# A change to a kernel

A Trainium2 kernel in Tile. Each change is traced through the code before it is run; then its result is given, and at the end why.

## The inputs

From the reference program:

~~~python
D_MODEL = 1024
BATCH = 1
SEQ = 512
DEPTH = 2
GROUP_W = D_MODEL // 2
HEAD_DIM = 64
N_HEADS = GROUP_W // HEAD_DIM
D_MIX = 3 * GROUP_W
NORM_EPS = 1e-6
DECAY_LORA = 64
ICL_LORA = 64
RWKV_IN = 3 * GROUP_W + DECAY_LORA + ICL_LORA
GN_EPS = 64e-5
CONV_W = 4
LRU_C = 8.0
Q_LORA = D_MODEL // 4
KV_LORA = D_MODEL // 8
QK_NOPE = 64
QK_ROPE = 32
V_DIM = HEAD_DIM
ROPE_BASE = 10000.0
Q_BLOCK = 128
SPLITS = (RWKV_IN, GROUP_W, GROUP_W, GROUP_W, Q_LORA, KV_LORA, QK_ROPE, GROUP_W)
D_IN = RWKV_IN + GROUP_W + GROUP_W + GROUP_W + Q_LORA + KV_LORA + QK_ROPE + GROUP_W
kernel_name = "hybrid_rwkv7_rglru_mla_heads"
~~~

The reference program's inputs, by name, type and shape:

~~~text
x: float32 [1, 512, 1024]
ln_g: float32 [2, 1024]
w_in: float32 [2, 1024, 4128]
rwkv_mu: float32 [2, 1664]
rwkv_w0: float32 [2, 512]
rwkv_w2: float32 [2, 64, 512]
rwkv_a0: float32 [2, 512]
rwkv_a2: float32 [2, 64, 512]
rwkv_k_k: float32 [2, 512]
rwkv_k_a: float32 [2, 512]
rwkv_r_k: float32 [2, 8, 64]
rwkv_lnx_g: float32 [2, 512]
rwkv_lnx_b: float32 [2, 512]
lru_conv_w: float32 [2, 4, 512]
lru_conv_b: float32 [2, 512]
lru_ga_w: float32 [2, 8, 64, 64]
lru_ga_b: float32 [2, 512]
lru_gx_w: float32 [2, 8, 64, 64]
lru_gx_b: float32 [2, 512]
lru_lam: float32 [2, 512]
lru_out_g: float32 [2, 512]
mla_q_norm_g: float32 [2, 256]
mla_w_uq: float32 [2, 256, 768]
mla_kv_norm_g: float32 [2, 128]
mla_w_ukv: float32 [2, 128, 1024]
mla_out_g: float32 [2, 512]
w_out: float32 [2, 1536, 1024]
final_g: float32 [1024]
~~~

## The kernel

This version passes the check below. Parts that the changes do not touch are left out, as marked.

~~~python
from contextlib import ExitStack
import concourse.bass as bass
import concourse.tile as tile
from concourse import mybir
from concourse._compat import with_exitstack
F32 = mybir.dt.float32
F32R = mybir.dt.float32r
BF16 = mybir.dt.bfloat16
I32 = mybir.dt.int32
AF = mybir.ActivationFunctionType
ALU = mybir.AluOpType
AX = mybir.AxisListType
PSUM = bass.MemoryType.PSUM
T = 512
D = 1024
DEPTH = 2
NH = 8
EPS = 1e-6
GN_EPS = 64e-5
LAT = 416
NEG = -1e30
EH = 0.6065306597126334
_VEC = [
    ("mu", 13), ("w0", 4), ("a0", 4), ("k_k", 4), ("k_a", 4), ("r_k", 4), ("lnx_g", 4), ("lnx_b", 4),
    ("cw", 16), ("cb", 4), ("ga_b", 4), ("gx_b", 4), ("lam", 4), ("out_g", 4), ("mla_g", 4), ("qn_g", 2), ("kvn_g", 1), ("ln_g", 8),
]
VO = {}
_o = 0
for _n, _c in _VEC:
    VO[_n] = _o
    _o += _c
NV = _o
_CST = [("ident", 128), ("amask", 128), ("cen", 128)]
CO = {}
_o = 0
for _n, _c in _CST:
    CO[_n] = (_o, _o + _c)
    _o += _c
NCST = _o
@with_exitstack
def body(ctx, tc, x, wc, wl, wo, w2a2, gagx, wuq, wukv, vec, ln_g, fin_g, cst, out, depth=DEPTH):
    nc = tc.nc
    V, A, G = nc.vector, nc.scalar, nc.gpsimd
    P1 = ctx.enter_context(tc.tile_pool(name="p1", bufs=1))
    SB = ctx.enter_context(tc.tile_pool(name="sb", bufs=1))
    PS = ctx.enter_context(tc.tile_pool(name="ps", bufs=1, space=PSUM))
    DR = ctx.enter_context(tc.tile_pool(name="dr", bufs=1, space=bass.MemoryType.DRAM))
    cnt = [0]
    QS, QH = "sssssussussu", "sssus,ssssu,uuu,u sssus,ssssu,uuu,u sssus,ssssu,uuu,u u,uuu,uu,uuuuuuuu"
    BN = (2, 2, 0, 0)
    ORD1 = "M0 L0 L1 C0 M1 C1 P0 L2 O0 M2 U1 O1 C2 U2 P1 L3 M3 C3 U0 P2 O2"
    ORD2 = "G0 U3 G1 P3 G2 Z0 Z1 O3 G3 X0 f4 Z2 f0 f1 J0 f2 J1 K0 f3 V0 K1 V1 f5 V2 V3"
    ORD3 = "B0 H0 H1 H2 H3 A3 H4 H5 H6 H7 N0 A2 B1 g0 g1 R0 t0 t6 t1 t2 t4 Y0 t5 t3 t7 T0 g2 g3 T1"
    LO = "0ig12uw3yvcm"
    Q1 = "aoooottttaaaooookvvqvkqvkqkqqqqq"
    WA, WB, WC, WD = 4, 2, 2, 5
    def tl(tag, shape, dt=F32, bufs=1):
        cnt[0] += 1
        return SB.tile(list(shape), dt, tag=tag, name=f"{tag}_{cnt[0]}", bufs=bufs)
    def g2(shape=(128, 512)):
        return tl("g2", shape, F32, bufs=11)
    def c2(shape=(128, 512), dt=F32):
        return tl("c2", shape, dt, bufs=7)
    def c4(shape, dt=F32):
        return tl("c4", shape, dt, bufs=10)
    def c8(shape):
        return tl("c8", shape, F32, bufs=1)
    def am(shape):
        return tl("am", shape, F32, bufs=2)
    def sm(shape):
        return tl("sm", shape, F32, bufs=24)
    def ps(shape=(128, 512)):
        cnt[0] += 1
        return PS.tile(list(shape), F32, tag="ps", name=f"ps_{cnt[0]}", bufs=2)
    def ck(shape=(128, 512)):
        cnt[0] += 1
        return PS.tile(list(shape), F32, tag="ck", name=f"ck_{cnt[0]}", bufs=2)
    def acc(shape=(128, 512)):
        cnt[0] += 1
        return PS.tile(list(shape), F32, tag="acc", name=f"acc_{cnt[0]}", bufs=4)
    def spill():
        cnt[0] += 1
        return DR.tile([128, 512], F32, name=f"dr_{cnt[0]}")
    last = [None]
    cur = [None]
    SETS = {"S": "sigmoid_and_others", "E": "natural_log_exp_and_others", "Q": "sqrt_and_others"}
    NOSYNC = mybir.DependencyInfo(mybir.DependencyClass.NoSync, mybir.DependencyReason.DATA)
    def chained(ins):
        ins = getattr(ins, "ins", ins)
        if last[0] is not None:
            tc.add_manual_dep(ins, last[0].name, NOSYNC, reason="table order")
        last[0] = ins
    PE = nc.tensor
    def act(out, in_, func, **kw):
        st = {AF.Sigmoid: "S", AF.Tanh: "S", AF.Sqrt: "Q"}.get(func, "E")
        if cur[0] != st:
            chained(A.preload_act_table_set(SETS[st]))
            cur[0] = st
        chained(A.activation(out=out, in_=in_, func=func, **kw))
    def copy(out, in_, **kw):
        i = A.activation(out=out, in_=in_, func=AF.Copy, **kw)
        return getattr(i, "ins", i)
    C = P1.tile([128, NCST], F32, name="C")
    xv = x.rearrange("(n p) d -> p n d", p=128)
    hsrc = {(tt, n): xv[:, tt, n * 512:(n + 1) * 512] for tt in range(4) for n in range(2)}
    h, hss, hg, xn = {}, {}, {}, {}
    def norm_gains(g):
        gb = c4([128, D])
        nc.sync.dma_start(out=gb, in_=g.partition_broadcast(128))
        return gb
    def x_load(tt):
        h[tt] = c4([128, D])
        for n in range(2):
            nc.sync.dma_start(out=h[tt][:, n * 512:(n + 1) * 512], in_=hsrc[tt, n])
    vecs = P1.tile([128, DEPTH, NV], F32, name="vecs")
    cmk = g2([128, 2, 128])
    raws, gb0 = {}, c4([128, D])
    def raw_weights(j, hf):
        raws[j, hf] = tl("wr", [128, 512], F32, bufs=3)
        nc.sync.dma_start(out=raws[j, hf], in_=wc[0, j, :, 4 * hf:4 * hf + 4, :].rearrange("p k c -> p (k c)"))
    loads = {
        "i": lambda: nc.sync.dma_start(out=C[:, 0:128], in_=cst[:, 0:128]),
        "v": lambda: nc.sync.dma_start(out=vecs, in_=vec),
        "c": lambda: nc.sync.dma_start(out=C[:, 128:NCST], in_=cst[:, 128:NCST]),
        "g": lambda: nc.sync.dma_start(out=gb0, in_=ln_g[0].partition_broadcast(128)),
        "m": lambda: nc.sync.dma_start(out=cmk, in_=cst[:, NCST + 1280:NCST + 1536].rearrange("p (a b) -> p a b", a=2)),
        "u": lambda: raw_weights(12, 0),
        "w": lambda: raw_weights(12, 1),
        "y": lambda: raw_weights(0, 0),
    }
    for t in LO:
        x_load(int(t)) if t.isdigit() else loads[t]()
    def cc(n):
        return C[:, CO[n][0]:CO[n][1]]
    ident, amask, cen = cc("ident"), cc("amask"), cc("cen")
    bones = P1.tile([128, 128], F32R, name="bones")
    cmask = P1.tile([128, 128], F32, name="cmask")
    ones2 = P1.tile([128, 2], F32, name="ones2")
    G.memset(ones2, 1.0)
    smask = P1.tile([128, 8, 64], F32, name="smask")
    G.memset(smask, 1.0)
    G.memset(smask[:, :, 0:1], 0.0)
    omu = P1.tile([128, DEPTH, 13], F32, name="omu")
    def rsqrt(ms, shape, tag=None):
        y, t = [tl(tag, shape, bufs=2) if tag else sm(shape) for _ in range(2)]
        V.tensor_scalar(out=y.bitcast(I32), in0=ms.bitcast(I32), scalar1=1, scalar2=None, op0=ALU.logical_shift_right)
        V.tensor_scalar(out=y.bitcast(I32), in0=y.bitcast(I32), scalar1=-1.0, scalar2=float(0x5F3759DF), op0=ALU.mult, op1=ALU.add)
        for _ in range(3):
            V.tensor_tensor(out=t, in0=y, in1=y, op=ALU.mult)
            V.scalar_tensor_tensor(out=t, in0=t, scalar=-0.5, in1=ms, op0=ALU.mult, op1=ALU.mult)
            V.scalar_tensor_tensor(out=y, in0=t, scalar=1.5, in1=y, op0=ALU.add, op1=ALU.mult)
        return y
    def f(ap):
        return ap.bitcast(F32)
    def split(src, H, L, eng_l=None):
        copy(H, src)
        return (eng_l or V).tensor_tensor(out=L, in0=src, in1=f(H), op=ALU.subtract)
    behind, hc = [], {}
    wn = [0]
    wmod = [4]
    def weights(src, n=512, raw=None):
        if raw is None:
            raw = tl("wr", [128, n], F32, bufs=3)
            nc.sync.dma_start(out=raw, in_=src)
        H = tl("wH", [128, n], F32R, bufs=4)
        L = tl("wL", [128, n], F32R, bufs=4)
        wn[0] += 1
        i = copy(H, raw)
        if behind:
            tc.add_manual_dep(i, behind.pop(0).name, NOSYNC, reason="issue order")
        (V if wn[0] % wmod[0] == 0 else G).tensor_tensor(out=L, in0=raw, in1=f(H), op=ALU.subtract)
        return H, L
    def mm3(o, a, b, start, stop):
        PE.matmul(o, a[0], b[0], start=start, stop=False)
        PE.matmul(o, a[0], b[1], start=False, stop=False)
        PE.matmul(o, a[1], b[0], start=False, stop=stop)
    def h_half(tt, n):
        if n == 0:
            hss[tt] = sm([128, 2])
        junk = g2()
        A.activation(out=junk, in_=h[tt][:, n * 512:(n + 1) * 512], func=AF.Square, scale=1.0 / 32.0, accum_out=hss[tt][:, n:n + 1])
    def h_rstd(tt):
        ms = sm([128, 1])
        V.scalar_tensor_tensor(out=ms, in0=hss[tt][:, 0:1], scalar=EPS, in1=hss[tt][:, 1:2], op0=ALU.add, op1=ALU.add)
        return rsqrt_ln(ms, [128, 1])
    def rsqrt_ln(ms, shape):
        y, t = sm(shape), sm(shape)
        act(y, ms, AF.Ln)
        act(y, y, AF.Exp, scale=-0.5)
        V.tensor_tensor(out=t, in0=y, in1=y, op=ALU.mult)
        V.scalar_tensor_tensor(out=t, in0=t, scalar=-0.5, in1=ms, op0=ALU.mult, op1=ALU.mult)
        V.scalar_tensor_tensor(out=y, in0=t, scalar=1.5, in1=y, op0=ALU.add, op1=ALU.mult)
        return y
    sp8 = P1.tile([128, DEPTH, 4], F32, name="sp8")
    nsp8 = P1.tile([128, DEPTH, 4], F32, name="nsp8")
# ... lines 196 to 213 left out
    def norm_start(l, gb):
        xn[l] = (tl("xH", [128, 8, T], F32R), tl("xL", [128, 8, T], F32R), gb)
    def norm_gain(l, tt, n):
        hg[tt, n] = g2()
        (G, V)[n].tensor_tensor(out=hg[tt, n], in0=h[tt][:, n * 512:(n + 1) * 512], in1=xn[l][2][:, n * 512:(n + 1) * 512], op=ALU.mult)
    def norm_tile(l, tt):
# ... lines 220 to 222 left out
        for j in range(2):
            p = ps([128, 4, 128])
            if l == 0:
                s = slice(512 * j, 512 * j + 512)
                src = g2()
                V.scalar_tensor_tensor(out=src, in0=h[tt][:, s], scalar=rs, in1=gb[:, s], op0=ALU.mult, op1=ALU.mult)
            else:
                src = hg[tt, j]
                V.tensor_scalar(out=src, in0=src, scalar1=rs, scalar2=None, op0=ALU.mult)
            for k in range(4):
                PE.transpose(p[:, k, :], src[:, k * 128:(k + 1) * 128], ident)
            xh = xH[:, 4 * j:4 * j + 4, c]
            hc[tt] = copy(xh, p)
            i = V.tensor_tensor(out=xL[:, 4 * j:4 * j + 4, c], in0=p, in1=f(xh), op=ALU.subtract)
        return i
    ov = out.rearrange("(n p) d -> p n d", p=128)
    def final_tile(tt):
        rs = h_rstd(tt)
        for n in range(2):
            y = hg[tt, n]
            if n:
                V.tensor_scalar(out=y, in0=y, scalar1=rs, scalar2=None, op0=ALU.mult)
            else:
                copy(y, y, scale=rs)
            (nc.sync, nc.scalar)[n].dma_start(out=ov[:, tt, n * 512:(n + 1) * 512], in_=y)
    def one_layer(l):
        def vc(n, j):
            o = VO[n] + j
            return vecs[:, l, o:o + 1]
        xH, xL, _ = xn[l]
        def xk(k):
            return xH[:, k, :], xL[:, k, :]
        def proj(j, halves=False):
            if halves:
                o = acc()
                W = [weights(wc[l, j, :, 4 * hf:4 * hf + 4, :].rearrange("p k c -> p (k c)"), raw=raws.pop((j, hf), None)) for hf in range(2)]
# ... lines 259 to 269 left out
        def proj_parts(j):
            o = acc()
            def part(hf):
                H, L = weights(wc[l, j, :, 4 * hf:4 * hf + 4, :].rearrange("p k c -> p (k c)"))
                for k in range(4):
                    s = slice(k * 128, (k + 1) * 128)
                    kk = 4 * hf + k
                    mm3(o, (H[:, s], L[:, s]), xk(kk), kk == 0, kk == 7)
            return o, [lambda: part(0), lambda: part(1)]
        def gate_raw(j, o=None):
            o = o or proj(j)
            z = g2()
            copy(z, o)
            return z
        def silu(z):
            s = g2()
            act(s, z, AF.Sigmoid)
            G.tensor_tensor(out=z, in0=z, in1=s, op=ALU.mult)
            return z
        def gate(j, o=None):
            return silu(gate_raw(j, o))
        def token_sums(sq):
            o = ck([128, 8])
            for tt in range(4):
                PE.matmul(o[:, 2 * tt:2 * tt + 2], sq[:, tt * 128:(tt + 1) * 128], ones2, start=True, stop=True)
            return o
        def mix_rstd(s, root=rsqrt):
            ms = sm([128, 8])
            V.tensor_scalar(out=ms, in0=s, scalar1=1.0 / 512.0, scalar2=EPS, op0=ALU.mult, op1=ALU.add)
            return root(ms, [128, 8])
        def ysplit(y, eng=None):
            t = c4([128, 2, T], F32R)
            split(y, t[:, 0, :], t[:, 1, :], eng or V)
            return t
        def out_steps(m, y):
            W, os = {}, {}
            def step(n, tt, k):
                if tt == 0 and k == 0:
                    W[n] = [weights(wo[l, m, n, :, i, :]) for i in range(4)]
                if k == 0:
                    os[n, tt] = tl("hp", [128, 512], bufs=3), acc()
                    nc.sync.dma_start(out=os[n, tt][0], in_=hsrc[tt, n])
                hp, o = os[n, tt]
                c = slice(tt * 128, (tt + 1) * 128)
                mm3(o, (y[k][:, 0, c], y[k][:, 1, c]), W[n][k], k == 0, k == 3)
                if k == 3:
                    V.tensor_tensor(out=hp, in0=o, in1=hp, op=ALU.add)
                    hd = spill()
                    nc.sync.dma_start(out=hd, in_=hp)
                    hsrc[tt, n] = hd
            return [lambda n=n, tt=tt, k=k: step(n, tt, k) for n in range(2) for tt in range(4) for k in range(4)]
        def out_parts(m, y, rs):
            os = {}
            def part(n, k):
                if k == 0:
                    for tt in range(4):
                        os[tt] = tl("hp", [128, 512], bufs=3), acc()
                        nc.sync.dma_start(out=os[tt][0], in_=hsrc[tt, n])
                W = weights(wo[l, m, n, :, k, :])
                for tt in range(4):
                    c = slice(tt * 128, (tt + 1) * 128)
                    mm3(os[tt][1], (y[k][:, 0, c], y[k][:, 1, c]), W, k == 0, k == 3)
                for tt in range(4) if k == 3 else ():
                    hp, o = os[tt]
                    V.scalar_tensor_tensor(out=hp, in0=o, scalar=rs[:, 2 * tt:2 * tt + 1], in1=hp, op0=ALU.mult, op1=ALU.add)
                    hd = spill()
                    nc.sync.dma_start(out=hd, in_=hp)
                    hsrc[tt, n] = hd
            return [lambda n=n, k=k: part(n, k) for n in range(2) for k in range(4)]
        def out_proj(m, y, rs, final):
# ... lines 340 to 344 left out
            for n in range(2):
                hps, os = {}, {}
                def start(tt):
                    hps[tt] = tl("hp", [128, 512], bufs=3)
                    nc.sync.dma_start(out=hps[tt], in_=hsrc[tt, n])
                    os[tt] = acc()
                def mm(tt, k, W):
                    c = slice(tt * 128, (tt + 1) * 128)
                    mm3(os[tt], (y[k][:, 0, c], y[k][:, 1, c]), W, k == 0, k == 3)
                def finish(tt):
# ... lines 355 to 362 left out
                    if not final or l + 1 < depth:
                        hd = spill()
                        nc.sync.dma_start(out=hd, in_=hv)
                        hsrc[tt, n] = hd
                    if final:
# ... lines 368 to 371 left out
                if final and n == 1:
                    W = [weights(wo[l, m, n, :, k, :]) for k in range(4)]
# ... lines 374 to 378 left out
                else:
                    for tt in range(4):
                        start(tt)
                    for k in range(4):
                        W = weights(wo[l, m, n, :, k, :])
# ... lines 384 to 390 left out
        def mixed(j, halves=False):
            o = proj(j, halves)
            pd = tl("hp", [128, T + 1], bufs=3)
            G.memset(pd[:, 0:1], 0.0)
            copy(pd[:, 1:T + 1], o, scale=vc("mu", j))
            m = g2()
            V.scalar_tensor_tensor(out=m, in0=o, scalar=omu[:, l, j:j + 1], in1=pd[:, 0:T], op0=ALU.mult, op1=ALU.add)
            return m
        w2, wa, wlo = c4([128, 2, T], F32R), c4([128, 2, T], F32R), c4([128, T], F32R)
        lo, hi = slice(0, 64), slice(64, 128)
        for i, rr in enumerate((lo, hi)):
            wf = g2()
            nc.sync.dma_start(out=wf, in_=w2a2[l, i])
            copy(w2[:, i, :], wf)
            G.tensor_tensor(out=wlo[rr], in0=wf[rr], in1=f(w2[rr, i, :]), op=ALU.subtract)
        m = mixed(12, True)
        act(m[lo], m[lo], AF.Tanh)
        for i, (rr, ro) in enumerate(((lo, hi), (hi, lo))):
            split(m[rr], wa[rr, i, :], wa[ro, i, :])
        AM = [am([128, 32, 128]) for _ in range(2)]
        UV = tl("UV", [128, 4, 8, 128])
        PC = tl("PC", [128, 4, 8], bufs=2)
        BT, AR, bonus = [], [], []
        def head_sums(s):
            H, L = c2(dt=F32R), c2(dt=F32R)
            split(s, H, L)
            o = ps()
            PE.matmul(o, bones, H, start=True, stop=False)
            PE.matmul(o, bones, L, start=False, stop=True)
            return o
        def ch8(ap):
            return ap.rearrange("p (c s) -> p c s", c=8)
        def ch42(ap, par):
            return ap.rearrange("p (c e s) -> p c e s", c=4, e=2)[:, :, par, :]
        sig, mix = {}, {}
        def low_rank(p):
            c = slice(p * 128, (p + 1) * 128)
            for i, (n, rr) in enumerate((("w0", lo), ("a0", hi))):
                o = ps()
                PE.matmul(o, w2[:, i, c], wa[:, i, :], start=True, stop=False)
                PE.matmul(o, wlo[rr, c], wa[rr, i, :], start=False, stop=True)
                s = g2()
                act(s, o, AF.Sigmoid, bias=vc(n, p))
                sig[n, p] = s
        def mixes(p):
            mix[p] = mixed(p, p == 0), mixed(4 + p), mixed(8 + p)
        def chain(p):
            r, k, v = mix[p]
            cl, a = sig["w0", p], sig["a0", p]
            V.tensor_tensor_scan(out=cl, data0=smask.rearrange("p c s -> p (c s)"), data1=cl, initial=0.0, op0=ALU.mult, op1=ALU.add)
            pw = g2([128, 8, 65])
            G.memset(pw[:, :, 0:1], 1.0)
            act(pw[:, :, 1:65], ch8(cl), AF.Exp, scale=-EH)
            Q = cl
# ... lines 445 to 448 left out
            V.tensor_scalar(out=sq, in0=o, scalar1=1e-24, scalar2=None, op0=ALU.max)
            y, t = g2(), c2()
            act(y, sq, AF.Ln, scale=65536.0)
            act(y, y, AF.Exp, scale=-0.5)
# ... lines 453 to 463 left out
            G.tensor_tensor(out=ch8(ar[:, 1, :]), in0=ch8(r), in1=pw[:, :, 1:65], op=ALU.mult)
            copy(PC[:, p, :], pw[:, :, 64])
            bk = c4([128, 8, 2, 64])
            for par in range(2):
# ... lines 468 to 471 left out
        def bonus_term(p):
            r, k, v, _ = mix[p]
            bo = r
            V.scalar_tensor_tensor(out=bo, in0=r, scalar=vc("r_k", p), in1=k, op0=ALU.mult, op1=ALU.mult)
            o = head_sums(bo)
            V.tensor_tensor(out=bo, in0=o, in1=v, op=ALU.mult)
            A.activation(out=bo, in_=bo, func=AF.Identity, bias=vc("lnx_b", p))
            bd = spill()
            nc.sync.dma_start(out=bd, in_=bo)
            bonus.append(bd)
        def products(p):
            ar, bk = AR[p], mix[p][3]
            for par in range(2):
                for e in range(2):
                    rr = slice(e * 64, (e + 1) * 64)
                    o = ps([128, 4, 128])
                    for cp in range(4):
                        ch = 2 * cp + par
                        PE.matmul(o[:, cp, :].rearrange("p (x s) -> p x s", x=2), bk[rr, ch, :, :].rearrange("p x s -> p (x s)"),
                                  ar[rr, :, ch * 64:(ch + 1) * 64], start=True, stop=True)
                    V.tensor_tensor(out=AM[par][:, p * 8 + e * 4:p * 8 + e * 4 + 4, :], in0=o,
                                    in1=amask.unsqueeze(1).to_broadcast([128, 4, 128]), op=ALU.mult)
            bt = c4([128, 8, 128])
            for j in range(2):
                o = ps()
                for i in range(4):
                    PE.transpose(o[:, i * 128:(i + 1) * 128], bk[:, 4 * j + i, :, :].rearrange("p x s -> p (x s)"), ident)
                copy(bt[:, 4 * j:4 * j + 4, :].rearrange("p a b -> p (a b)"), o)
            BT.append(bt)
        def values(p):
            v = mix[p][2]
            o = ps([128, 4, 128])
            for cp in range(4):
                PE.matmul(o[64:128, cp, :], v[:, (2 * cp) * 64:(2 * cp + 1) * 64], cen, start=True, stop=True)
                PE.matmul(o[0:64, cp, :], v[:, (2 * cp + 1) * 64:(2 * cp + 2) * 64], cen, start=True, stop=True)
            copy(UV[64:128, p, 0::2, :], o[64:128])
            copy(UV[0:64, p, 1::2, :], o[0:64])
        gza = []
        steps = {"L": low_rank, "M": mixes, "C": chain, "O": bonus_term, "P": products, "U": values}
        def run(order):
            for s in order.split():
                steps[s[0]](int(s[1]))
        run(ORD1)
        if l == 0:
            decay_rates()
        wmod[0] = WA
        gza = []
        def gate_a(p):
            z = gate(13 + p)
            zd = spill()
            nc.sync.dma_start(out=zd, in_=z)
            gza.append(zd)
        steps["G"] = gate_a
        gz = []
        steps["Z"] = lambda j: gz.append(gate(21 + j))
        yb = []
        stb = {}
        gw = tl("w2", [128, 2, 4, 64])
        nc.sync.dma_start(out=gw, in_=gagx[l])
        st = {}
        def lru_a(*js, o=None):
            for j in js:
                o = o or proj(17 + j)
                ub = g2([128, T + 3])
                G.memset(ub[:, 0:3], 0.0)
                copy(ub[:, 3:], o)
                xc = g2()
                A.activation(out=xc, in_=o, func=AF.Identity, scale=vc("cw", 12 + j), bias=vc("cb", j))
                for t in range(3):
                    V.scalar_tensor_tensor(out=xc, in0=ub[:, t:t + T], scalar=vc("cw", 4 * t + j), in1=xc, op0=ALU.mult, op1=ALU.add)
                gt = []
                for w in range(2):
                    o = ps()
                    for e in range(2):
                        hr = slice(64 * e, 64 * e + 64)
                        PE.matmul(o[hr, :], gw[hr, w, j, :], xc[hr, :], start=True, stop=True)
                    s = g2()
                    act(s, o, AF.Sigmoid, bias=vc("gx_b" if w else "ga_b", j))
                    gt.append(s)
                G.tensor_tensor(out=gt[1], in0=gt[1], in1=xc, op=ALU.mult)
                th = g2()
                act(th, gt[0], AF.Tanh, scale=sp8[:, l, j:j + 1])
                st[j] = (gt[0], gt[1], th)
                o = None
        def lru_b(*js):
            for j in js:
                a, bx, th = st[j]
                act(a, a, AF.Exp, scale=nsp8[:, l, j:j + 1])
                a2 = g2()
                G.tensor_tensor(out=a2, in0=a, in1=a, op=ALU.mult)
                V.scalar_tensor_tensor(out=a2, in0=a2, scalar=1.0, in1=th, op0=ALU.add, op1=ALU.mult)
                V.tensor_scalar(out=a2, in0=a2, scalar1=1.0e-34, scalar2=None, op0=ALU.max)
                st[j] += (a2,)
            for j in js:
                a, bx, th, a2 = st[j]
                act(a2, a2, AF.Sqrt)
                G.tensor_tensor(out=bx, in0=bx, in1=a2, op=ALU.mult)
                hs = th
                V.tensor_tensor_scan(out=hs, data0=a, data1=bx, initial=0.0, op0=ALU.mult, op1=ALU.add)
                sq = a2
                if j == 0:
                    stb[0] = tl("sqn", [128, T])
                    A.activation(out=stb[0], in_=hs, func=AF.Square)
                else:
                    A.activation(out=sq, in_=hs, func=AF.Square)
                    G.tensor_tensor(out=stb[0], in0=stb[0], in1=sq, op=ALU.add)
                V.scalar_tensor_tensor(out=hs, in0=hs, scalar=vc("out_g", j), in1=gz[j], op0=ALU.mult, op1=ALU.mult)
                yb.append(hs)
        inv = {}
        def substitute():
            X = c4([128, 32, 32])
            for q in range(4):
                par, blk = q // 2, q % 2
                rows = slice(32 * q, 32 * q + 32)
                V.transpose(out=X[rows].rearrange("p t s -> p (t s)"), in_=AM[par][rows, :, blk * 32:(blk + 1) * 32].rearrange("p s t -> p t s"))
            tm = tl("xt", [128, 240])
            for k in range(1, 31):
                n = 31 - k
                tv = tm[:, 0:n * k].rearrange("p (t s) -> p t s", t=n)
                V.tensor_tensor(out=tv, in0=X[:, k + 1:32, k:k + 1].to_broadcast([128, n, k]),
# ... lines 592 to 596 left out
            TT = inv["T"] = c8([128, 64, 32])
# ... lines 598 to 603 left out
        def corner_left(hf):
            go = ck([128, 16, 32])
            for i in range(16):
                for par in range(2):
                    r0 = slice(64 * par, 64 * par + 32)
                    r1 = slice(64 * par + 32, 64 * par + 64)
                    sy = 16 * hf + i
                    PE.matmul(go[r1, i, :], AM[par][r0, sy, 32:64], inv["X1"][r0, :, sy], start=True, stop=True)
            gs = inv[hf] = c2([128, 16, 32])
            for par in range(2):
                r1 = slice(64 * par + 32, 64 * par + 64)
                copy(gs[r1], go[r1])
        def corner_right(hf):
            xo, TT = ck([128, 32, 16]), inv["T"]
            for i in range(16):
                for par in range(2):
                    r0 = slice(64 * par, 64 * par + 32)
                    r1 = slice(64 * par + 32, 64 * par + 64)
                    PE.matmul(xo[r0, :, i], inv[hf][r1, i, :], TT[r1, 32:64, 16 * hf + i], start=True, stop=True)
            for par in range(2):
                r0 = slice(64 * par, 64 * par + 32)
                copy(TT[r0, 32:64, 16 * hf:16 * hf + 16], xo[r0])
        R0 = []
        def a_values(p):
# ... lines 628 to 631 left out
            for e in range(2):
                for cp in range(4):
                    for par in range(2):
                        kr_ = slice(64 * (1 - par), 64 * (1 - par) + 64)
                        ur = slice(64 * par, 64 * par + 64)
                        PE.matmul(o[ur, e * 4 + cp, :], AM[par][kr_, p * 8 + e * 4 + cp, 0:64], UV[kr_, p, 2 * cp + par, e * 64:(e + 1) * 64],
                                  start=True, stop=True)
            copy(R0[p // 2][:, p % 2, :, :], o)
        PX = {}
        def fill(n):
            if n % 2 == 0:
                PX[n // 2] = proj_parts((24, 17, 18)[n // 2])
            PX[n // 2][1][n % 2]()
            if n == 1:
                gz.append(gate(24, PX[0][0]))
            elif n % 2:
                lru_a(n // 2 - 1, o=PX[n // 2][0])
        steps.update({"X": lambda _: substitute(), "J": corner_left, "K": corner_right, "V": a_values, "f": fill})
        yts = []
        vr = tl("vr", [128, 4, 4, 2])
        S = [None] * 8
        def chunk(ch):
# ... lines 654 to 656 left out
            if ch:
                rt = c2([128, 2, 4, 64])
                for e in range(2):
                    hr = slice(64 * e, 64 * e + 64)
                    uo = ck([128, 4, 64])
                    for p in range(4):
                        PE.matmul(uo[ur, p, :], AR[p][hr, 0, ch * 64:(ch + 1) * 64], S[ch][hr, p, :], start=True, stop=True)
                    for hf in range(2):
                        V.tensor_tensor(out=rt[ur, e, 2 * hf:2 * hf + 2, :], in0=uo[ur, 2 * hf:2 * hf + 2, :],
                                        in1=R0[hf][ur, :, e * 4 + cp, :], op=ALU.add)
            to = ck([128, 2, 4, 64])
            for e in range(2):
                for p in range(4):
                    r = rt[ur, e, p, :] if ch else R0[p // 2][ur, p % 2, e * 4 + cp, :]
                    PE.matmul(to[ur, e, p, :], inv["T"][ur, :, p * 8 + e * 4 + cp], r, start=True, stop=True)
            copy(UV[ur, :, ch, 0:64], to[ur, 0])
            V.tensor_copy(out=UV[ur, :, ch, 64:128], in_=to[ur, 1])
            if ch < 7:
                so = ck([128, 4, 64])
                for p in range(4):
                    for e in range(2):
                        hr = slice(64 * e, 64 * e + 64)
                        hc = slice(e * 64, (e + 1) * 64)
                        PE.matmul(so[hr, p, :], BT[p][:, ch, hc], UV[:, p, ch, hc], start=True, stop=True)
                sn = S[ch + 1] = tl("S", [128, 4, 64], bufs=3)
                pc = PC[:, :, ch:ch + 1].to_broadcast([128, 4, 64])
                if ch:
# ... lines 684 to 691 left out
            for e in range(2):
                yo = ck([128, 4, 64])
                hr = slice(64 * e, 64 * e + 64)
                hc = slice(e * 64, (e + 1) * 64)
                for p in range(4):
                    for q in range(2):
                        c = 2 * cp + q
                        uq = slice(64 * q, 64 * q + 64)
                        if c:
                            PE.matmul(yo[uq, p, :], AR[p][hr, 1, c * 64:(c + 1) * 64], S[c][hr, p, :], start=True, stop=False)
                    for q in range(2):
                        c = 2 * cp + q
                        uq = slice(64 * q, 64 * q + 64)
                        PE.matmul(yo[uq, p, :], AM[q][:, p * 8 + e * 4 + cp, 64:128], UV[:, p, c, hc], start=c == 0, stop=True)
                V.tensor_copy(out=yt[:, :, e, :], in_=yo)
                A.activation(out=sq[:, :, e, :], in_=yo, func=AF.Square)
            V.tensor_reduce(out=vr[:, cp, :, :], in_=sq, axis=AX.X, op=ALU.add)
            yts.append(yt)
        def group_norm():
            V.tensor_scalar(out=vr, in0=vr, scalar1=1.0 / 64.0, scalar2=GN_EPS, op0=ALU.mult, op1=ALU.add)
            rs = rsqrt(vr, [128, 4, 4, 2], "vr2")
            for cp in range(4):
                V.tensor_tensor(out=yts[cp], in0=yts[cp], in1=rs[:, cp].unsqueeze(3).to_broadcast([128, 4, 2, 64]), op=ALU.mult)
        lat, ln_t, gzc = {}, {}, []
        misc = {}
        def lat_products(kk):
            wmod[0] = WC
            if kk == 0:
                lat.update((tt, acc([128, LAT])) for tt in range(4))
                ktab = misc["k"] = tl("xt", [128, 2, 4, 32])
                nc.sync.dma_start(out=ktab, in_=cst[:, NCST + 1024:NCST + 1280].rearrange("p (e n c) -> p e n c", e=2, n=4))
            W = weights(wl[l, :, kk, :], LAT)
            for tt in range(4):
                c = slice(tt * 128, (tt + 1) * 128)
                mm3(lat[tt], (xH[:, kk, c], xL[:, kk, c]), W, kk == 0, kk == 7)
        def latents(part):
            if part == 0:
                for tt in range(4):
                    ln_t[tt] = g2([128, 448])
                    copy(ln_t[tt][:, 0:LAT], lat[tt])
                return
            kcos, ksin = misc["k"][:, 0], misc["k"][:, 1]
            lst = sm([128, 4, 2])
            for tt in range(4):
                j1, q = g2([128, 256]), ln_t[tt]
                A.activation(out=j1, in_=q[:, 0:256], func=AF.Square, scale=1.0 / 16.0, accum_out=lst[:, tt, 0:1])
                A.activation(out=j1[:, 0:128], in_=q[:, 256:384], func=AF.Square, scale=1.0 / 8.0, accum_out=lst[:, tt, 1:2])
# ... lines 739 to 742 left out
            for tt in range(4):
                q = ln_t[tt]
                V.tensor_scalar(out=q[:, 0:256], in0=q[:, 0:256], scalar1=rl[:, tt, 0:1], scalar2=None, op0=ALU.mult)
                V.tensor_scalar(out=q[:, 256:384], in0=q[:, 256:384], scalar1=rl[:, tt, 1:2], scalar2=None, op0=ALU.mult)
                a, b = tl("ro", [128, 32], bufs=4), tl("ro", [128, 32], bufs=4)
                V.tensor_tensor(out=a, in0=q[:, 384:416], in1=kcos[:, tt, :], op=ALU.mult)
                for d in range(2):
# ... lines 750 to 752 left out
        def b_sums(_):
            misc["rsb"] = mix_rstd(token_sums(stb[0]))
        def b_split(_):
            yb[:] = [ysplit(y) for y in yb]
# ... lines 757 to 761 left out
        qtab = c4([128, 2, T])
        nc.sync.dma_start(out=qtab, in_=cst[:, NCST:NCST + 1024].rearrange("p (e t) -> p e t", e=2))
        latT = {}
        def lat_step(s):
            p = ps()
            if s == 3:
                for tt in range(4):
                    PE.transpose(p[0:64, tt * 128:(tt + 1) * 128], ln_t[tt][:, 384:448], ident)
                latT[3] = p
                return
            for tt in range(4):
                PE.transpose(p[:, tt * 128:(tt + 1) * 128], ln_t[tt][:, s * 128:(s + 1) * 128], ident)
            H, L = (lambda t: (t[:, 0, :], t[:, 1, :]))(c4([128, 2, T], F32R))
            gv = vc("qn_g", s) if s < 2 else vc("kvn_g", 0)
            copy(H, p, scale=gv)
            V.scalar_tensor_tensor(out=L, in0=p, scalar=gv, in1=f(H), op0=ALU.mult, op1=ALU.subtract)
            latT[s] = H, L
        ya = []
        def ya_step(p):
            bo, zz = g2(), g2()
            nc.sync.dma_start(out=bo, in_=bonus[p])
            nc.sync.dma_start(out=zz, in_=gza[p])
            G.tensor_tensor(out=bo, in0=bo, in1=zz, op=ALU.mult)
            o = ps()
            for cp in range(4):
                PE.transpose(o[:, cp * 128:(cp + 1) * 128], yts[cp][:, p, :, :].rearrange("p a b -> p (a b)"), ident)
            V.scalar_tensor_tensor(out=zz, in0=o, scalar=vc("lnx_g", p), in1=zz, op0=ALU.mult, op1=ALU.mult)
            V.tensor_tensor(out=zz, in0=zz, in1=bo, op=ALU.add)
            ya.append(ysplit(zz))
        op1 = out_parts(1, yb, rsb)
        WW = {}
        seqs = {"t": [lambda s=s: lat_step(s) for s in range(4)], "a": [lambda p=p: ya_step(p) for p in range(4)], "o": op1}
        K2 = am([128, 4, 2, T])
        def key_step(p):
# ... lines 796 to 799 left out
            s = slice(p * 128, (p + 1) * 128)
            mm3(o, (WK[0][:, s], WK[1][:, s]), latT[2], True, True)
            copy(K2[0:64, p, 0, :], o[0:64, :])
            copy(K2[64:128, p, 1, :], o[64:128, :])
            if p == 0:
                copy(K2[64:128, 0, 0, :], kr[0:64, :])
                copy(K2[0:64, 0, 1, :], kr[0:64, :])
            else:
                V.tensor_copy(out=K2[64:128, p, 0, :], in_=K2[64:128, 0, 0, :])
                V.tensor_copy(out=K2[0:64, p, 1, :], in_=K2[0:64, 0, 1, :])
        uvt = tl("UV", [128, 2, 2048])
        Vt = uvt[:, 0, :].rearrange("p (t h i) -> p t h i", t=4, h=8)
        PT = uvt[:, 1, :].rearrange("p (k t) -> p k t", k=4)
        def value_step(tt):
            if tt == 0:
                WW["v"] = weights(wukv[l, :, 512:1024])
            WV = WW["v"]
            c = slice(tt * 128, (tt + 1) * 128)
            o = ps()
            mm3(o, (latT[2][0][:, c], latT[2][1][:, c]), WV, True, True)
            copy(Vt[:, tt, :, :].rearrange("p h i -> p (h i)"), o)
        qT = am([128, 8, T])
        def query_step(h):
            hh, i = h // 4, h % 4
            if i == 0:
                WW["q"] = [weights(wuq[l, hh, :, k, :]) for k in range(2)]
            WQ = WW["q"]
            o = acc()
            s = slice(i * 128, (i + 1) * 128)
            for k in range(2):
                mm3(o, (WQ[k][0][:, s], WQ[k][1][:, s]), latT[k], k == 0, k == 1)
            V.tensor_tensor(out=qT[:, h, :], in0=o, in1=qtab[:, i % 2, :], op=ALU.mult)
        for n, fn, c in (("k", key_step, 4), ("v", value_step, 4), ("q", query_step, 8)):
            seqs[n] = [lambda fn=fn, i=i: fn(i) for i in range(c)]
        for s in Q1:
            seqs[s].pop(0)()
        yc = []
        stc = tl("sqn", [128, T])
        Pm = {}
        def score_steps(p):
            if p % 2:
                big = c8([128, 4, T])
                pb = [c2()] + [big[:, i, :] for i in range(4)]
            else:
                pb = [c2() for _ in range(5)]
            P = {}
            for e in range(2):
                P[e, 0], P[e, 2] = pb[2 * e + 1][:, 0:128], pb[2 * e + 1][:, 128:512]
                P[e, 1], P[e, 3] = pb[0][:, 256 * e:256 * e + 256], pb[2 * e + 2]
            Pm[p] = P
            nm, su = sm([128, 8]), sm([128, 8])
            def step(e, qt):
                n, i = (qt + 1) * 128, 4 * e + qt
                hd = 2 * p + e
                o = acc()
                PE.matmul(o[:, 0:n], qT[:, hd, qt * 128:n], K2[:, p, e, 0:n], start=True, stop=True)
                V.tensor_tensor(out=o[:, qt * 128:n], in0=o[:, qt * 128:n], in1=cmask, op=ALU.add)
                V.tensor_reduce(out=nm[:, i:i + 1], in_=o[:, 0:n], axis=AX.X, op=ALU.max, negate=True)
                pm = P[e, qt]
                act(pm[:, 0:n], o[:, 0:n], AF.Exp, bias=nm[:, i:i + 1], accum_out=su[:, i:i + 1])
                rc = sm([128, 1])
                V.reciprocal(out=rc, in_=su[:, i:i + 1])
                V.tensor_scalar(out=pm[:, 0:n], in0=pm[:, 0:n], scalar1=rc, scalar2=None, op0=ALU.mult)
            return [lambda e=e, qt=qt: step(e, qt) for qt in range(4) for e in range(2)]
        def heads(p, fill):
            ot = ck()
            for kt in range(4):
                n = (4 - kt) * 128
                pts = []
                for e in range(2):
                    o = ps()
                    for qt in range(kt, 4):
                        PE.transpose(o[:, (qt - kt) * 128:(qt - kt + 1) * 128], Pm[p][e, qt][:, kt * 128:(kt + 1) * 128], ident)
                    pt = PT[:, 2 * (kt % 2) + e, :]
                    copy(pt[:, 0:n], o[:, 0:n])
                    pts.append(pt)
                fill[kt]()
                for e in range(2):
                    PE.matmul(ot[e * 64:(e + 1) * 64, kt * 128:T], Vt[:, kt, 2 * p + e, :], pts[e][:, 0:n], start=(kt == 0), stop=(kt == 3))
            if p == 0:
                A.activation(out=stc, in_=ot, func=AF.Square)
            else:
                sq = g2()
                A.activation(out=sq, in_=ot, func=AF.Square)
                G.tensor_tensor(out=stc, in0=stc, in1=sq, op=ALU.add)
            y = g2()
            V.scalar_tensor_tensor(out=y, in0=ot, scalar=vc("mla_g", p), in1=gzc[p], op0=ALU.mult, op1=ALU.mult)
            yc.append(y)
        units = out_steps(0, ya)
        ahead = []
        def emit(s):
            for t in s:
                q = ahead if t == "s" else units
                if q:
                    q.pop(0)()
        ahead += score_steps(0)
        emit(QS)
        for p, s in enumerate(QH.split(" ")):
            emit("s" * len(ahead))
            if p < 3:
                ahead += score_steps(p + 1)
            heads(p, [lambda t=t: emit(t) for t in s.split(",")])
        emit("u" * 32)
        out_proj(2, [ysplit(y) for y in yc], lambda: mix_rstd(token_sums(stc), rsqrt_ln), True)
    norm_start(0, gb0)
    for tt in range(4):
        for n in range(2):
            h_half(tt, n)
        last_v = norm_tile(0, tt)
        behind += [hc[tt]] * BN[tt]
        if tt == 3:
            with tc.issue_after(getattr(last_v, "ins", last_v)):
                V.tensor_scalar(out=omu, in0=vecs[:, :, 0:13], scalar1=-1.0, scalar2=1.0, op0=ALU.mult, op1=ALU.add)
                V.tensor_copy(out=bones, in_=cmk[:, 1, :])
                V.tensor_copy(out=cmask, in_=cmk[:, 0, :])
    for l in range(depth):
        one_layer(l)
def _constants():
    import numpy as np
    f32 = np.float32
    p = np.arange(128)
    ident = np.eye(128, dtype=f32)
    bones = (p[:, None] // 64 == p[None, :] // 64).astype(f32)
    s = p[:, None] % 64
    t = p[None, :] % 64
    amask = np.where(p[None, :] < 64, s < t, s <= t).astype(f32)
    cmask = np.where(p[None, :] <= p[:, None], 0.0, NEG).astype(f32)
    inv = (f32(10000.0) ** (-np.arange(16, dtype=f32) * f32(2.0) / f32(32.0))).astype(f32)
    ang = np.arange(T, dtype=f32)[:, None] * inv[None, :]
    cos, sin = np.cos(ang).astype(f32), np.sin(ang).astype(f32)
    c2, s2 = np.concatenate([cos, cos], 1), np.concatenate([-sin, sin], 1)
    sc = f32(96.0 ** -0.5)
    qt = np.empty((128, 2, T), f32)
    qt[0:64, 0] = sc
    qt[64:96, 0] = c2.T * sc
    qt[96:128, 0] = s2.T * sc
    qt[64:128, 1] = sc
    qt[0:32, 1] = c2.T * sc
    qt[32:64, 1] = s2.T * sc
    kc = c2.reshape(4, 128, 32).transpose(1, 0, 2).reshape(128, 128)
    ks = s2.reshape(4, 128, 32).transpose(1, 0, 2).reshape(128, 128)
    parts = {"ident": ident, "amask": amask, "cen": ident - bones / f32(64.0)}
    return np.ascontiguousarray(np.concatenate([parts[n] for n, _ in _CST] + [qt.reshape(128, 1024), kc, ks, cmask, bones], axis=1))
def _layout(i):
    import numpy as np
    i = {k: np.asarray(v) for k, v in i.items()}
    w = i["w_in"]
    L = DEPTH
    cols = np.concatenate([np.arange(0, 1664), np.arange(1664, 3200), np.arange(3616, 4128)])
    wc = w[:, :, cols].reshape(L, 8, 128, 29, 128).transpose(0, 3, 2, 1, 4)
    lc = np.arange(3200, 3616)
    wl = w[:, :, lc].reshape(L, 8, 128, LAT).transpose(0, 2, 1, 3)
    wo = i["w_out"].reshape(L, 3, 4, 128, 2, 512).transpose(0, 1, 4, 3, 2, 5)
    w2a2 = np.stack([np.concatenate([i[n], i[n]], axis=1) for n in ("rwkv_w2", "rwkv_a2")], axis=1)
    gg = np.stack([i["lru_ga_w"], i["lru_gx_w"]], axis=1).reshape(L, 2, 4, 128, 64).transpose(0, 3, 1, 2, 4)
    uq = i["mla_w_uq"].reshape(L, 2, 128, 8, 96)
    hc = []
    for h in range(8):
        n, r = np.arange(64), np.arange(64, 96)
        sw = np.concatenate([r[16:], r[:16]])
        o = np.concatenate([n, r, sw]) if h % 2 == 0 else np.concatenate([r, sw, n])
        hc.append(uq[:, :, :, h, :][..., o])
    uq = np.stack(hc, axis=3).reshape(L, 2, 128, 2, 4, 128).transpose(0, 3, 2, 1, 4, 5).reshape(L, 2, 128, 2, 512)
    ukv = i["mla_w_ukv"].reshape(L, 128, 8, 128)
    ukv = np.concatenate([ukv[..., :64].reshape(L, 128, 512), ukv[..., 64:].reshape(L, 128, 512)], axis=2)
    def ch(a, n):
        return a.reshape(L, n, 128).transpose(2, 0, 1)
    vs = {
        "mu": ch(i["rwkv_mu"], 13), "w0": ch(i["rwkv_w0"], 4), "a0": ch(i["rwkv_a0"], 4), "k_k": ch(i["rwkv_k_k"], 4),
        "k_a": ch(i["rwkv_k_a"], 4), "r_k": ch(i["rwkv_r_k"].reshape(L, 512), 4), "lnx_g": ch(i["rwkv_lnx_g"], 4),
        "lnx_b": ch(i["rwkv_lnx_b"], 4), "cw": ch(i["lru_conv_w"].reshape(L, 2048), 16), "cb": ch(i["lru_conv_b"], 4),
        "ga_b": ch(i["lru_ga_b"], 4), "gx_b": ch(i["lru_gx_b"], 4), "lam": ch(i["lru_lam"], 4), "out_g": ch(i["lru_out_g"], 4),
        "mla_g": ch(i["mla_out_g"], 4), "qn_g": ch(i["mla_q_norm_g"], 2), "kvn_g": ch(i["mla_kv_norm_g"], 1), "ln_g": ch(i["ln_g"], 8),
    }
    vec = np.concatenate([vs[n] for n, _ in _VEC], axis=2)
    arrays = {
        "x": i["x"][0], "wc": wc, "wl": wl, "wo": wo, "w2a2": w2a2, "gagx": gg, "wuq": uq, "wukv": ukv, "vec": vec,
        "ln_g": i["ln_g"], "fin_g": i["final_g"], "cst": _constants(),
    }
    return {k: np.ascontiguousarray(v) for k, v in arrays.items()}
_ORDER = ["x", "wc", "wl", "wo", "w2a2", "gagx", "wuq", "wukv", "vec", "ln_g", "fin_g", "cst"]
def kernel(**inputs):
    import numpy as _np
    import concourse.bacc as _bacc
    import concourse.tile as _tile
    from concourse import mybir as _mybir
    from concourse.bass_utils import run_bass_kernel_spmd as _run
    nc = _bacc.Bacc("TRN2", target_bir_lowering=False, num_devices=1)
    lay = _layout(inputs)
    arrays, args = {}, []
    for name in _ORDER:
        a = lay[name]
        arrays[f"in_{name}_dram"] = a
        args.append(nc.dram_tensor(f"in_{name}_dram", a.shape, _mybir.dt.from_np(a.dtype), kind="ExternalInput").ap())
    args.append(nc.dram_tensor("out_0_dram", (T, D), F32, kind="ExternalOutput").ap())
    with _tile.TileContext(nc) as tc:
        body(tc, *args)
    r = _run(nc, [arrays], core_ids=[0])
    return r.results[0]["out_0_dram"].reshape(1, T, D)
~~~

## The check

Each version is built for the chip and then run in the instruction-level simulator with its race detector on. The run must end, and the outputs must be finite and agree with the reference within bounds. A version can fail by a data race, a semaphore race, a deadlock, NaN or inf, wrong values, a read of memory that it has not written, or a refusal by the build. The simulator fills memory that was never written with NaN and refuses most reads of bytes that still belong to an earlier tile. Tile gives a tile its slot at its first write; tiles of one tag take their slots in the order in which the code first writes them, while other ready work may be reordered; a deadlock over slots is found when the kernel is built. The race detector takes semaphore waits and drains, with what follows from them, as order. Queue order serves between TensorE's matmuls and transposes, except in the row-tile case below; on another engine it does not order a compute instruction's write after an earlier compute instruction's read, whatever the distance. It also counts as data races, when nothing orders them, two engines on one PSUM bank and 32-partition quadrant, reads included; two matmuls from different row tiles of one tiling mode into one bank and quadrant; and two Pool instructions in which different Q7 cores both read or both write the same 16 partitions, the cores being counted from each operand's start partition. A wait on an engine's compute instruction covers its earlier compute instructions. Most reads of SBUF or PSUM bytes last written under another tensor's name are refused, padding included.

## Change 1, to the kernel above

~~~diff
--- before.py
+++ after.py
@@ -58,7 +58,7 @@
         cnt[0] += 1
         return SB.tile(list(shape), dt, tag=tag, name=f"{tag}_{cnt[0]}", bufs=bufs)
     def g2(shape=(128, 512)):
-        return tl("g2", shape, F32, bufs=11)
+        return tl("g2", shape, F32, bufs=12)
     def c2(shape=(128, 512), dt=F32):
         return tl("c2", shape, dt, bufs=7)
     def c4(shape, dt=F32):
@@ -85,6 +85,7 @@
     cur = [None]
     SETS = {"S": "sigmoid_and_others", "E": "natural_log_exp_and_others", "Q": "sqrt_and_others"}
     NOSYNC = mybir.DependencyInfo(mybir.DependencyClass.NoSync, mybir.DependencyReason.DATA)
+    SYNC = mybir.DependencyInfo(mybir.DependencyClass.Sync, mybir.DependencyReason.DATA)
     def chained(ins):
         ins = getattr(ins, "ins", ins)
         if last[0] is not None:
@@ -526,8 +527,9 @@
         steps["Z"] = lambda j: gz.append(gate(21 + j))
         yb = []
         stb = {}
-        gw = tl("w2", [128, 2, 4, 64])
-        nc.sync.dma_start(out=gw, in_=gagx[l])
+        gw = [g2([128, 4, 128]) for _ in range(2)]
+        for w in range(2):
+            nc.sync.dma_start(out=gw[w], in_=gagx[l, :, w])
         st = {}
         def lru_a(*js, o=None):
             for j in js:
@@ -542,9 +544,7 @@
                 gt = []
                 for w in range(2):
                     o = ps()
-                    for e in range(2):
-                        hr = slice(64 * e, 64 * e + 64)
-                        PE.matmul(o[hr, :], gw[hr, w, j, :], xc[hr, :], start=True, stop=True)
+                    PE.matmul(o, gw[w][:, j, :], xc, start=True, stop=True)
                     s = g2()
                     act(s, o, AF.Sigmoid, bias=vc("gx_b" if w else "ga_b", j))
                     gt.append(s)
@@ -871,11 +871,13 @@
                     for qt in range(kt, 4):
                         PE.transpose(o[:, (qt - kt) * 128:(qt - kt + 1) * 128], Pm[p][e, qt][:, kt * 128:(kt + 1) * 128], ident)
                     pt = PT[:, 2 * (kt % 2) + e, :]
-                    copy(pt[:, 0:n], o[:, 0:n])
+                    made = copy(pt[:, 0:n], o[:, 0:n])
                     pts.append(pt)
                 fill[kt]()
                 for e in range(2):
-                    PE.matmul(ot[e * 64:(e + 1) * 64, kt * 128:T], Vt[:, kt, 2 * p + e, :], pts[e][:, 0:n], start=(kt == 0), stop=(kt == 3))
+                    i = PE.matmul(ot[e * 64:(e + 1) * 64, kt * 128:T], Vt[:, kt, 2 * p + e, :], pts[e][:, 0:n], start=(kt == 0), stop=(kt == 3))
+                    if e == 0:
+                        tc.add_manual_dep(getattr(i, "ins", i), made.name, SYNC, reason="both heads")
             if p == 0:
                 A.activation(out=stc, in_=ot, func=AF.Square)
             else:
@@ -951,7 +953,10 @@
     wl = w[:, :, lc].reshape(L, 8, 128, LAT).transpose(0, 2, 1, 3)
     wo = i["w_out"].reshape(L, 3, 4, 128, 2, 512).transpose(0, 1, 4, 3, 2, 5)
     w2a2 = np.stack([np.concatenate([i[n], i[n]], axis=1) for n in ("rwkv_w2", "rwkv_a2")], axis=1)
-    gg = np.stack([i["lru_ga_w"], i["lru_gx_w"]], axis=1).reshape(L, 2, 4, 128, 64).transpose(0, 3, 1, 2, 4)
+    gs = np.stack([i["lru_ga_w"], i["lru_gx_w"]], axis=1).reshape(L, 2, 4, 2, 64, 64)
+    gg = np.zeros((L, 128, 2, 4, 128), gs.dtype)
+    for e in range(2):
+        gg[:, 64 * e:64 * e + 64, :, :, 64 * e:64 * e + 64] = gs[:, :, :, e].transpose(0, 3, 1, 2, 4)
     uq = i["mla_w_uq"].reshape(L, 2, 128, 8, 96)
     hc = []
     for h in range(8):
~~~

### Trace

1. The hunks, in order.
   - `g2` goes from bufs=11 to bufs=12 (SBUF tag "g2").
   - `SYNC` is a new DependencyInfo.
   - `gw` changes from one `tl("w2", [128, 2, 4, 64])` tile to two g2 tiles `[128, 4, 128]`, each loaded by its own sync-queue DMA from `gagx[l, :, w]`.
   - In `lru_a`, two K=64 matmuls per gate become one K=128 matmul into the whole `ps` tile.
   - In `heads`, the e=0 value matmul gets a Sync edge from the last `copy`.
   - In `_layout`, `gg` becomes a zero-padded block-diagonal array (L, 128, 2, 4, 128).

2. g2 space. The largest printed g2 tile is `[128, 8, 65]`, 520 × 4 = 2080 bytes per partition, so one more slot costs 2080 bytes. The "w2" tile was 2·4·64·4 = 2048 bytes and its tag appears nowhere else in the printed lines. Net growth is 32 bytes per partition if no left-out line uses that tag. That is small.

3. Layout of `gg`. `gs` is (L, 2, 4, 2, 64, 64) and `gs[:, :, :, e]` is (L, 2, 4, 64, 64). `transpose(0, 3, 1, 2, 4)` gives (L, 64, 2, 4, 64), which matches `gg[:, 64*e:64*e+64, :, :, 64*e:64*e+64]`. The remaining entries come from `np.zeros`. `gagx[l, :, w]` is [128, 4, 128], the shape of `gw[w]`, and every byte is loaded before use.

4. The gate matmul. `PE.matmul(o, gw[w][:, j, :], xc, start=True, stop=True)` has a 128×128 stationary operand, a 128×512 moving operand and a 512-column fp32 output, exactly one 2 KiB PSUM bank. The Trainium skill's PSUM page allows one matmul up to one bank. Output rows 0–63 use only input rows 0–63, because the off-diagonal blocks are zero. Could NaN in the other half of `xc` leak through 0·NaN? `xc` is written on all 128 partitions by the activation, so its rows are real values. The arithmetic matches the old pair.

5. The Sync edge. `made` after the e loop is the ACT copy for e=1. It needs the transposes into its own `o`, which precede both value matmuls. `fill[kt]()` lies between, but nothing there is made to precede the copy by the new edge. The edge runs forward in program order, from an ACT instruction to a PE instruction, so it closes no cycle by itself. The e=1 matmul already reads that `pt`. This place is sound.

6. Slots of g2. Both `gw` tiles now live in the rotating tag. How long? Their last readers are the gate matmuls of the last `lru_a`. `fill` calls `lru_a(n // 2 - 1, ...)`: f3 gives j=0 and f5 gives j=1. The j=2 and j=3 columns come only after ORD2. ORD3 has A3 and A2; their dispatch line is left out, but `lru_b` reads `st[j]`, which only `lru_a` sets, and `out_parts(1, yb, rsb)` uses four entries of `yb`. So both gw tiles stay live past f5.

7. First trips after gw, layer 0. After ORD1, U3, O3 and P3 are still owed, so `mix[3]` keeps r, k, v: 3 tiles. With gw that is 5. G0 runs `gate(13)`: `z` and `s` make 7, then `z` is spilled and both go free, back to 5. G1 and G2 repeat this. Z0 and Z1 each leave one `z` in `gz`: 7. O3 finishes r, k and v by `bonus.append(bd)`, and U3 was earlier, so the count drops to 4. G3 peaks at 6 and returns to 4.

8. Middle trips. Z2 leaves `gz[2]`: 5. f0 takes only weight tags and an `acc` bank. f1 runs `gz.append(gate(24, PX[0][0]))`: 6, that is gw 2 plus gz 4. f3 runs `lru_a(0)`: `ub` 7 and `xc` 8. `ub` ends after the three convolution steps, `gt[0]` and `gt[1]` follow, `xc` ends at the GpSimd product, and `th` is taken. `st[0]` holds three tiles: 9.

9. f5 runs `lru_a(1)`. `ub` makes 10 and `xc` 11. `gt[0]` makes 12, or 11 once `ub` is released. `gt[1]` makes 12 with `xc` still live. `th` then needs `xc` gone, and `G.tensor_tensor(out=gt[1], in0=gt[1], in1=xc, ...)` ends it without needing any new g2 tile. `th` therefore gets the twelfth slot. At the end the live set is gw 2, gz 4, `st[0]` 3, `st[1]` 3: exactly 12 of 12.

10. What can release one of those twelve? gz[0..3], `st[0]` and `st[1]` are consumed only by `lru_b`. Before `lru_b` finishes reading any of them for the last time it writes `a2 = g2()`, with `G.tensor_tensor(out=a2, in0=a, in1=a, op=ALU.mult)`. `act(a, a, AF.Exp, ...)` before it is in place and frees nothing. `gz[j]` is read after the scan, which needs `bx` multiplied by the square root of `a2`. So `a2` is a thirteenth tile.

11. Could another order escape? gw is freed only by `lru_a(2)` and `lru_a(3)`, and each starts with `ub = g2([128, T + 3])`, also a thirteenth tile. First writes within one tag keep code order, so a later g2 tile cannot overtake anyway. Whichever of the two the left-out dispatch puts first (ORD3 begins with B0), the first g2 write after f5 finds no free slot, and every release depends on a write behind it. A step in the left-out lines that takes a g2 tile first would block in the same way.

12. The count against the passing code. With gw in "w2" and bufs=11, the same point has gz 4 plus st 6 = 10, so one `a2` takes the eleventh slot and `lru_b` for one j can finish. How many j one B step hands to `lru_b` stands in a left-out line; one at a time fits 11 exactly. The change adds two long-lived tiles and only one slot, so usable slots fall from 11 to 10 while 11 are the minimum there.

13. Remaining places. After the gate change `o` is written by one full-array matmul, and the ACT read of `o` waits on it through Tile. The two gw DMAs write separate tiles, so no order between them is needed. `made.name` follows the form used in `weights`, and `getattr(i, "ins", i)` the form used in `copy`. Nothing here fails earlier than the slots.

14. Weighing. The layout, the block-diagonal matmul and the Sync edge hold. The slot fault is certain on every schedule: twelve g2 tiles are live after f5 in layer 0, and the next g2 write in `lru_b` or `lru_a` waits on releases that lie behind it. A slot deadlock is found when the kernel is built. Forecast: deadlock over the g2 slots, before any numbers exist.

Verdict before the run: it deadlocks (chance of passing: 4 in 100).

### Result

The version deadlocked.

~~~text
DeadlockException: Deadlock detected!
Tile hp_603_3119 (needed by I-3121, InstDMACopy from kernel.py::328) is waiting for a slot of tag 'hp' of pool 'sb' (bufs=3); all of that tag's slots are held by hp_597_3110, hp_599_3113, hp_601_3116.
Tile g2_402_2057 (needed by I-2058, InstTensorTensor from kernel.py::561) is waiting for a slot of tag 'g2' of pool 'sb' (bufs=12); all of that tag's slots are held by g2_267_1241, g2_268_1242, g2_315_1464, g2_324_1506, g2_355_1699, g2_364_1741, g2_381_1900, g2_383_1904, g2_384_1907, g2_396_2010, g2_398_2014, g2_399_2017.
Tile acc_518_2771 (needed by I-2783, InstMatmult from kernel.py::175) is waiting for a slot of tag 'acc' of pool 'ps' (bufs=4); all of that tag's slots are held by acc_434_2289, acc_480_2586, acc_496_2666, acc_505_2709.
Tile wH_536_2851 (needed by I-2853, InstActivation from kernel.py::102) is waiting for a slot of tag 'wH' of pool 'sb' (bufs=4); all of that tag's slots are held by wH_524_2779, wH_527_2797, wH_530_2815, wH_533_2833.
Tile wr_548_2915 (needed by I-2916, InstDMACopy from kernel.py::165) is waiting for a slot of tag 'wr' of pool 'sb' (bufs=3); all of that tag's slots are held by wr_535_2849, wr_542_2879, wr_545_2897.
If the tiles on a line above must be live at the same time, raise bufs= for their tag or give some of them another tag.
  line 1000, in kernel: with _tile.TileContext(nc) as tc:
~~~

## Trying a fix

Steps 9 to 11 found this fault: `g2_402_2057`, wanted by I-2058, is the `a2` of step 10, and the twelve held names are the live set of step 9. This repair takes the gate weights out of "g2" without new bytes: one block-diagonal tile per `j`.

~~~diff
--- before.py
+++ after.py
@@ -59,5 +59,5 @@
         return SB.tile(list(shape), dt, tag=tag, name=f"{tag}_{cnt[0]}", bufs=bufs)
     def g2(shape=(128, 512)):
-        return tl("g2", shape, F32, bufs=12)
+        return tl("g2", shape, F32, bufs=11)
     def c2(shape=(128, 512), dt=F32):
         return tl("c2", shape, dt, bufs=7)
@@ -528,11 +528,10 @@
         yb = []
         stb = {}
-        gw = [g2([128, 4, 128]) for _ in range(2)]
-        for w in range(2):
-            nc.sync.dma_start(out=gw[w], in_=gagx[l, :, w])
         st = {}
         def lru_a(*js, o=None):
             for j in js:
                 o = o or proj(17 + j)
+                gw = tl("w2", [128, 2, 128], bufs=2)
+                nc.sync.dma_start(out=gw, in_=gagx[l, :, :, j, :])
                 ub = g2([128, T + 3])
                 G.memset(ub[:, 0:3], 0.0)
@@ -545,5 +544,5 @@
                 for w in range(2):
                     o = ps()
-                    PE.matmul(o, gw[w][:, j, :], xc, start=True, stop=True)
+                    PE.matmul(o, gw[:, w, :], xc, start=True, stop=True)
                     s = g2()
                     act(s, o, AF.Sigmoid, bias=vc("gx_b" if w else "ga_b", j))
~~~

After f5 only four gates and six state tiles remain, ten of 11 "g2" slots, as in the passing kernel, so `a2` gets its slot. Two "w2" tiles of 1024 bytes take the old 2048, so SBUF does not grow. Each is released by its own two gate matmuls. The remaining risks are the new order of small loads and the Sync edge in `heads`; both look harmless. Chance of passing: 88 in 100.

The patched version passed the check.

The run confirms that ten long-lived tiles and one `a2` fit in 11 "g2" slots and that the full-array gate matmuls and the Sync edge build and give right values together; the patched version was not run on a chip. The patch cures the fault. It gives up the twelfth "g2" slot and the two early loads: each `j` loads its own weights, and the third load waits for the first tile's matmuls. Taking the weights out of "g2" was a choice, not the only repair that the rules allow.

## Why change 1 failed

First writes within one tag keep code order, and a slot comes free only after the last use of the tile in it. The check's text gives the first rule. A tag therefore stops when the next first write finds every holder waiting on work behind that write. Before the change `gw` had the tag "w2" to itself, so its long life took no "g2" slot, and 11 slots left one free for `a2`.

On a chip. The build stops while the instructions are being ordered, so no program exists and nothing reaches a chip.

The trace in hindsight. Steps 6 to 10 decided it and hold: they gave the live set and named the thirteenth tile, `a2`. Step 11 left open whether `lru_b` or `lru_a` asks first; the message settles it for `a2`. Step 7's three live tiles of `mix[3]` rest on `chain`, which is partly left out, but they are gone before the deadlock. Step 12's "one at a time fits 11 exactly" holds as a count, but how many j one B step takes stands in a left-out line, and the pass at `bufs=11` does not settle it: with two j, the second `a2` could take a slot that the scan of the first j frees, since that scan does not need the second `a2`. The block-diagonal layout of step 3, the matmul of step 4 and the Sync edge of step 5 also stand in the patched version.

To carry over. When a long-lived tile moves into a rotating tag, count the tiles live at the tag's tightest point and find which later first write must come before any release; raising `bufs` by less than the number of tiles moved in can leave that write without a slot.
